# A change to a kernel

A Trainium2 kernel in raw Bass. Each change is traced through the code before it is run; then its result is given, and at the end why.

## The inputs

From the reference program:

~~~python
D_MODEL = 1024
BATCH = 1
SEQ = 2048
DEPTH = 1
DEC_BATCH = 1
DEC_SEQ = 32
PAST_LEN = 1024
CHUNK = 64
D_MIX = 2 * D_MODEL
N_MIX_GROUPS = 4
D_GROUP = D_MIX // N_MIX_GROUPS
CONV_W = 4
LRU_BLOCK = 64
LRU_BLOCKS = D_GROUP // LRU_BLOCK
LRU_C = 8.0
RWKV_HEAD = 64
RWKV_HEADS = D_GROUP // RWKV_HEAD
RWKV_RANK_W = 64
RWKV_RANK_A = 64
RWKV_SHIFT_W = 3 * D_GROUP + RWKV_RANK_W + RWKV_RANK_A
RWKV_DECAY_SCALE = 0.6065306597126334
RWKV_LN_EPS = 64e-5
SSD_HEAD = 64
SSD_HEADS = D_GROUP // SSD_HEAD
SSD_STATE = 64
SSD_GROUPS = 2
SSD_CONV_CH = D_GROUP + 2 * SSD_GROUPS * SSD_STATE
HGRN_HEADS = 8
HGRN_DK = D_GROUP // HGRN_HEADS
HGRN_DV = D_GROUP // HGRN_HEADS
MEM_LEN = 256
MEM_HEADS = 4
MEM_HEAD_DIM = D_MODEL // MEM_HEADS
NORM_EPS = 1e-6
SPLITS = (D_GROUP, D_GROUP, RWKV_SHIFT_W, D_GROUP, SSD_CONV_CH, SSD_HEADS, D_GROUP, D_GROUP, D_GROUP, D_GROUP, D_GROUP)
D_IN_PROJ = 8 * D_GROUP + RWKV_SHIFT_W + SSD_CONV_CH + SSD_HEADS
~~~

The reference program's inputs, by name, type and shape:

~~~text
x_prompt: float32 [1, 2048, 1024]
x_sample: float32 [1, 32, 1024]
state_lru_conv: float32 [1, 1, 3, 512]
state_lru_h: float32 [1, 1, 512]
state_rwkv_shift: float32 [1, 1, 1664]
state_rwkv_wkv: float32 [1, 1, 8, 64, 64]
state_ssd_conv: float32 [1, 1, 3, 768]
state_ssd_h: float32 [1, 1, 8, 64, 64]
state_hgrn_s: float32 [1, 1, 8, 64, 64]
cache_mem_k: float32 [1, 1, 256, 4, 256]
cache_mem_v: float32 [1, 1, 256, 4, 256]
mem_prompt: float32 [1, 256, 1024]
g_pre: float32 [1, 1024]
g_post: float32 [1, 1024]
g_pre_x: float32 [1, 1024]
g_post_x: float32 [1, 1024]
w_in: float32 [1, 1024, 6536]
w_out: float32 [1, 2048, 1024]
lru_conv_w: float32 [1, 4, 512]
lru_conv_b: float32 [1, 512]
lru_w_r: float32 [1, 8, 64, 64]
lru_b_r: float32 [1, 512]
lru_w_i: float32 [1, 8, 64, 64]
lru_b_i: float32 [1, 512]
lru_lambda: float32 [1, 512]
rwkv_mu: float32 [1, 1664]
rwkv_w0: float32 [1, 512]
rwkv_w_up: float32 [1, 64, 512]
rwkv_a0: float32 [1, 512]
rwkv_a_up: float32 [1, 64, 512]
rwkv_k_k: float32 [1, 512]
rwkv_k_a: float32 [1, 512]
rwkv_r_k: float32 [1, 8, 64]
rwkv_ln_g: float32 [1, 512]
rwkv_ln_b: float32 [1, 512]
ssd_conv_w: float32 [1, 4, 768]
ssd_conv_b: float32 [1, 768]
ssd_dt_bias: float32 [1, 8]
ssd_a_log: float32 [1, 8]
ssd_d: float32 [1, 8]
ssd_norm_g: float32 [1, 512]
hgrn_lb_logits: float32 [1, 512]
hgrn_norm_g: float32 [1, 512]
mem_g: float32 [1, 1024]
mem_w_q: float32 [1, 1024, 1024]
mem_w_k: float32 [1, 1024, 1024]
mem_w_v: float32 [1, 1024, 1024]
mem_w_o: float32 [1, 1024, 1024]
~~~

## The kernel

This version passes the check below. Parts that the changes do not touch are left out, as marked.

~~~python
from contextlib import ExitStack
import concourse.bass as bass
from concourse import mybir
F32 = mybir.dt.float32
F32R = mybir.dt.float32r
ALU = mybir.AluOpType
ACT = mybir.ActivationFunctionType
AX_X = mybir.AxisListType.X
P = 128
BANK = 512
D_MODEL = 1024
D_GROUP = 512
CONV_W = 4
HALO = CONV_W - 1
HEADS = 8
HEAD = 64
PAIRS = HEADS // 2
SUB = 32
MEM_LEN = 256
MEM_HEADS = 4
MEM_HEAD_DIM = D_MODEL // MEM_HEADS
# ... lines 22 to 26 left out
NORM_EPS = 1e-6
RWKV_LN_EPS = 64e-5
KT = D_MODEL // P
YT = D_MIX // P
XA, GA, PB, GB, XBC, Z, QD, FD, ID, GD, N_CH_TILES = 0, 4, 8, 21, 25, 31, 35, 39, 43, 47, 51
HK2, HQ2, HQ, HK = XA, GA, QD, FD
RHAT, KAPPA, BNEG, KHAT, RK, RW_V, N_PC_TILES = PB, PB + 4, 51, 55, 59, 63, 67
# ... lines 34 to 37 left out
        self.sem, self.names, self.base, self.seen = sem, table.setdefault(key, []), 1, []
        self.index = {n: k + 1 for k, n in enumerate(self.names)}
# ... lines 40 to 42 left out
        self.base, self.seen = i * len(self.names) + 1, []
# ... lines 44 to 47 left out
    def at(self, name, ago=0):
# ... lines 49 to 53 left out
def load_ln_and_exp(nc, act):
    act.add_instruction(mybir.InstLoadActFuncSet(name=nc.get_next_instruction_name(), act_func_set_id=6,
                                                 engine=mybir.EngineType.Activation, ins=[], outs=[]))
def bc(ap, dim, n):
    v = ap.unsqueeze(dim)
    shape = list(v.shape)
    shape[dim] = n
    return v.broadcast_to(shape)
def next_place(nc):
    return -(-nc.sbuf_base // 32) * 32
def placed(nc, name, shape, dtype, at):
    return nc.alloc_sbuf_tensor_at(name, shape, dtype, offset=at)
# ... lines 66 to 76 left out
def project_pass(nc, x_prompt, x_sample, g_pre, w_in, a, pc, dts, yt, h_ends, r_ends, state_in, states_out, TP, TS):
# ... lines 78 to 80 left out
    NT = TP // P
    LEAD = 4
    M_LAST = TP - (GROUPS - 1) * N
    assert GROUPS * N == TALL and LEAD + N <= BANK and TS <= P and 0 < M_LAST < N
    units = [("dt", Z)]
# ... lines 86 to 100 left out
    EDGES, OUTS, THS = 23, 7, 2
# ... lines 102 to 110 left out
        kind, n = units[u]
        if kind in has_edges:
# ... lines 113 to 118 left out
        if kind in has_tanh:
# ... lines 120 to 122 left out
        made = [(name, u, g) for name in {"dt": (), "conv": (), "forget": (), "query": ("hq", "hq2")}.get(kind, ("out",))]
# ... lines 124 to 146 left out
    with ExitStack() as ctx:
        def sb(name, shape, dtype=F32):
            return ctx.enter_context(nc.sbuf_tensor(f"in_{name}", shape, dtype))
        used = []
        def sem(name):
            used.append(ctx.enter_context(nc.semaphore(f"in_{name}")))
            return used[-1]
        ctx.enter_context(nc.allow_non_contiguous_dma(reason="states and vectors over channels, once"))
# ... lines 155 to 159 left out
        XB = 3
        x_in = [placed(nc, f"in_x_in{j}", [P, D_MODEL], F32, full_at + (2 + j) * KB4) for j in range(XB)]
        assert 5 * KB4 <= 4 * (2 * TALL + 1000)
        rstd = sb("rstd", [P, XB])
        eps = sb("eps", [P, 1])
        one = sb("one", [P, 1])
        tiny = sb("tiny", [P, 1])
        ident = sb("ident", [P, P])
# ... lines 168 to 207 left out
        first = sb("first", [P, N + SUB])
# ... lines 209 to 218 left out
        ps = ctx.enter_context(nc.psum_tensor("in_ps", [P, 8, BANK], F32))
        const_in, link_s, const_made, vectors_in = sem("const_in"), sem("link"), sem("const_made"), sem("vectors_in")
# ... lines 221 to 223 left out
        normed_at, turned, normed = sem("normed_at"), sem("turned"), sem("normed")
# ... lines 225 to 229 left out
        stored = [sem(f"stored{j}") for j in range(OUTS)]
# ... lines 231 to 245 left out
        block = ctx.enter_context(nc.Block())
# ... lines 247 to 256 left out
        vectors = [(lru_b[:, 0, :], col(a["lru_b_r"])), (lru_b[:, 1, :], col(a["lru_b_i"])), (lam[:, :], col(a["lru_lambda"])),
                   (lru_h0[:, :], lru_h_of(state_in)),
                   (rw_b[:, 0, :], col(a["rwkv_w0"])), (rw_b[:, 1, :], col(a["rwkv_a0"])),
                   (rw_vec[:, 0, :], col(a["rwkv_k_k"])), (rw_vec[:, 1, :], col(a["rwkv_k_a"])),
                   (rw_vec[:, 3, :], col(a["rwkv_r_k"].rearrange("a h k -> a (h k)"))),
                   (dt_par[:, 0, :], a["ssd_dt_bias"].broadcast_to([P, HEADS])),
# ... lines 263 to 370 left out
            def link(ins):
                count[0] += 1
                ins.then_inc(link_s, 1)
                pool.wait_ge(link_s, count[0])
# ... lines 375 to 598 left out
        def _(vec):
            MUL, ADD, SUBTRACT = ALU.mult, ALU.add, ALU.subtract
# ... lines 601 to 635 left out
                def link(ins):
                    n_sp[0] += 1
                    ins.then_inc(sp_vec, 1)
                    vec.wait_ge(sp_vec, n_sp[0])
# ... lines 640 to 783 left out
                def link(ins):
                    n[0] += 1
                    ins.then_inc(dt_copied_parts, 1)
                    vec.wait_ge(dt_copied_parts, n[0])
# ... lines 788 to 1060 left out
    def sb(name, shape):
        return ctx.enter_context(nc.sbuf_tensor(f"{tag}_{name}", shape, F32))
    c = {
        "ident": sb("ident", [P, P]),
# ... lines 1065 to 1082 left out
def fill_masks(pool, link, c, L):
    half = [slice(0, 64), slice(64, 128)]
    link(pool.memset(c["ones"][:, :], 1.0 / 512))
    link(pool.memset(c["headones"][:, :], 0.0))
    link(pool.memset(c["headmean"][:, :], 0.0))
# ... lines 1088 to 1096 stand in the diff
    link(pool.memset(c["causal"][:, :, :], 1.0))
    link(pool.memset(c["subcausal"][:, :], 1.0))
# ... lines 1099 to 1106 left out
    for a in half:
        for k, base in ((0, -1), (1, 0)):
# ... lines 1109 to 1112 left out
        link(pool.affine_select(out=v, in_=v, compare_op=ALU.is_ge, fill=0.0, base=0,
                                pattern=[[1, L]], channel_multiplier=-1))
# ... lines 1115 to 1119 left out
        link(pool.affine_select(out=v, in_=v, compare_op=ALU.not_equal, fill=1.0, base=0,
                                pattern=[[-1, L]], channel_multiplier=1))
        for n in c["levels"]:
# ... lines 1123 to 1125 left out
            link(pool.affine_select(out=v, in_=v, compare_op=ALU.is_ge, fill=0.0, base=n - 1,
                                    pattern=[[2 * n, L // (2 * n)], [0, 2 * n]], channel_multiplier=-1))
        v = c["low1"][a, :].rearrange("p (b r) -> p b r", r=2)
        link(pool.affine_select(out=v, in_=v, compare_op=ALU.is_equal, fill=0.0, base=-1,
                                pattern=[[-2, L // 2], [0, 2]], channel_multiplier=1))
class MixerConstants:
    def __init__(self, nc, ctx, w, L, state_in):
        def sb(name, shape):
            return ctx.enter_context(nc.sbuf_tensor(f"mixc_{name}", shape, F32))
        self.L = L
        self.masks = make_masks(nc, ctx, L, "mixc")
        self.kvec = sb("kvec", [P, 3, 4])
        self.gains = sb("gains", [P, 2, 4])
        self.eps = sb("eps", [P, 3])
# ... lines 1140 to 1145 stand in the diff
        self.loads = [
            (self.kvec[:, 0, :], col(w["rwkv_ln_g"])), (self.kvec[:, 1, :], col(w["rwkv_ln_b"])),
            (self.gains[:, 0, :], col(w["ssd_norm_g"])), (self.gains[:, 1, :], col(w["hgrn_norm_g"])),
# ... lines 1149 to 1152 left out
        self.loads += state_views(state_in, self.hg_sample, self.turn)
    def load(self, sync):
        for dst, src in self.loads:
            sync.dma_start(dst, src).then_inc(self.loaded, 16)
# ... lines 1157 to 1162 stand in the diff
    halves = [slice(0, 64), slice(64, 128)]
    out = [(hg[:, :, :], s["hgrn_s"].rearrange("a b (q h) k v -> (h k) (a b q) v", h=2))]
    for h in range(2):
        wk = s["wkv"].rearrange("a b (q h) v k -> h v (a b q) k", h=2)
        out.append((turned[halves[h], 0, :, :], wk[h, :, :, :]))
# ... lines 1168 to 1174 stand in the diff
    halves = [slice(0, 64), slice(64, 128)]
    hrows = [slice(0, L), slice(64, 64 + L)]
    with ExitStack() as ctx:
        def sb(name, shape):
            return ctx.enter_context(nc.sbuf_tensor(f"{tag}_{name}", shape, F32))
        def sem(name):
            return ctx.enter_context(nc.semaphore(f"{tag}_{name}"))
        ctx.enter_context(nc.allow_non_contiguous_dma(reason="vectors over channels, one value per partition, once"))
        c, kvec, gains, eps = constants.masks, constants.kvec, constants.gains, constants.eps
        ps = ctx.enter_context(nc.psum_tensor(f"{tag}_ps", [P, 8, BANK], F32))
# ... lines 1185 to 1211 left out
        bv = by_channel("bv")
# ... lines 1213 to 1224 left out
        hv_tok, hk_key, hs_mid = (of_heads(n, HEAD) for n in ("hv_tok", "hk_key", "hs_mid"))
# ... lines 1226 to 1231 stand in the diff
        states_stored = sem("states_stored")
# ... lines 1233 to 1237 left out
        states_set, turn_pe = sem("states_set"), sem("turn_pe")
# ... lines 1239 to 1256 left out
        block = ctx.enter_context(nc.Block())
# ... lines 1258 to 1281 left out
        def _(sync):
# ... lines 1283 to 1289 left out
            def load(i, j, n):
                cols = bass.ds(i * TT, TT)
                of = lambda t, n: pc[t:t + n, :, cols].rearrange("t p m -> p t m")
                chunks = h_ends[:, :, bass.ds(i * NCH, NCH), :].rearrange("q p c b -> p q c b")
                parts = ((gate_io[j][:, 4:8, :], of(Z, 4)), (hg_in[j][:, 8:20, :], of(QD, 12)), (hg_in[j][:, 0:8, :], of(HK2, 8)),
                         (ends[j][:, :, :, :], chunks), (gate_io[j][:, 0:4, :], of(GB, 4)), (gate_io[j][:, 8:12, :], of(GD, 4)))
                one_by_one(parts, loaded[j], n * 16 * LOADS)
# ... lines 1297 to 1311 left out
            def one_by_one(parts, arrived, first):
                for d, (dst, src) in enumerate(parts):
                    if d:
                        sync.wait_ge(arrived, first + 16 * d)
                        settle()
                    sync.dma_start(dst, src).then_inc(arrived, 16)
            def settle():
                sync.sem_inc(waits_met, 1)
            def store(i, j):
# ... lines 1321 to 1324 left out
                sync.dma_start(yt[0][4:YT, :, bass.ds(i * TT, TT)].rearrange("t p m -> p t m"),
                               gate_io[j][:, :, :]).then_inc(stored, 16)
            def tile(n, j):
# ... lines 1328 to 1333 left out
                store(i, j)
# ... lines 1335 to 1344 stand in the diff
            i = PROMPT - NB
            at_tile(i)
            sync.wait_ge(padded, 7)
            sample_in()
# ... lines 1349 to 1354 stand in the diff
            store(i, i % NB)
            n_out = 0
            for k, (s, state, turned) in enumerate(zip(states_out, states, turns)):
                sync.wait_ge(turned_out, 2 * k + 2)
                for src, dst in state_views(s, state[2], turned):
                    n_out += 1
                    sync.dma_start(dst, src).then_inc(states_stored, 16)
            sync.wait_ge(states_stored, 16 * n_out)
            sync.wait_ge(stored, 16 * PROMPT)
            sync.wait_ge(lru_in, 16)
            sync.wait_ge(ahead_in, 16 * len(ahead))
        def chunk(ap, k):
# ... lines 1367 to 1372 stand in the diff
                pool.wait_ge(*steps.last())
# ... lines 1374 to 1422 left out
            g_f.start(pool)
# ... lines 1424 to 1431 stand in the diff
                act.activation(o, x, fn, scale=scale, **k).then_inc(*a_s.did(name))
# ... lines 1433 to 1450 left out
            def front_norm_ln():
                act.wait_ge(*pe_f.at("yc_ms"))
                f(rms[:, :], ps[:, 0, 0:TT], ACT.Ln, "yc_ln", bias=eps[:, 1:2])
            def front_norm_exp():
# ... lines 1455 to 1465 stand in the diff
                    for k in range(NCH):
                        act.wait_ge(*pe_s.at(f"tu{m}_{k}"))
                        for r in rows:
                            b(tu_inv[r, k, first:2, :, :].rearrange("p a q t -> p (a q t)"), ps[r, 1 + k, first * 4 * L:8 * L],
# ... lines 1470 to 1507 left out
                b(yb2[:, :, w], yb2[:, :, w], ACT.Exp, "yb_rstd", -0.5)
            a_s.start(act)
            a_f.start(act)
# ... lines 1511 to 1518 stand in the diff
            def settle():
                pe.sem_inc(waits_met, 1)
            def tile_of(b, n=4):
                return ps[:, b, 0:n * TT].rearrange("p (q t) -> p q t", q=n)
            def flat(x):
                return x[:, :, :].rearrange("p a b -> p (a b)")
            def turn_states(src_of, bank):
                for k in range(2):
                    for h in halves:
# ... lines 1528 to 1535 stand in the diff
                    pe.wait_ge(*a_s.at(f"hk_key{rows[-1].start}"))
# ... lines 1537 to 1541 left out
            def front_cb(j):
                pe.wait_ge(*v_f.at("seg"))
                settle()
                mm(ps[0:TT, 0, 0:TT], xbc[j][halves[0], 4, :], xbc[j][halves[0], 5, :]).then_inc(*pe_f.did("cb0"))
                pe.wait_ge(*pe_f.last())
                settle()
                mm(ps[0:TT, 0, TT:2 * TT], xbc[j][halves[1], 4, :], xbc[j][halves[1], 5, :]).then_inc(*pe_f.did("cb"))
            def front_x_tok(j, prev):
# ... lines 1550 to 1555 left out
                pe.transpose(ps[0:TT, 0, 0:P], xbc[j][:, 4, :], ident[:, :]).then_inc(*pe_f.did("x_tok"))
# ... lines 1557 to 1574 left out
            def front_norm():
                pe.wait_ge(*a_f.at("yc_square"))
                settle()
                for t in range(4):
# ... lines 1579 to 1593 stand in the diff
                        hh, q = h % 2, h // 2
                        last = mm(ps[hrows[hh], o, (k * PAIRS + q) * width:(k * PAIRS + q + 1) * width],
# ... lines 1596 to 1631 left out
            def body(j, n, more, state, coming):
# ... lines 1633 to 1778 left out
                mm(tile_of(7)[:, :, w], c["headmean"][:, :], yd2[:, :, w]).then_inc(*pe_s.did("yd_ms"))
                pe.wait_ge(*a_s.at("yb_copy"))
                settle()
                mm(tile_of(2)[:, :, w], c["headmean"][:, :], yb[:, :, w]).then_inc(*pe_s.did("yb_mean"))
# ... lines 1783 to 1787 left out
                mm(tile_of(2)[:, :, w], c["headmean"][:, :], yb2[:, :, w]).then_inc(*pe_s.did("yb_var"))
# ... lines 1789 to 1793 left out
        @block.vector
        def _(vec):
            count = [0]
            def link(ins):
# ... lines 1798 to 1810 stand in the diff
                def tt(o, a, b, op, name):
                    vec.tensor_tensor(o, a, b, op).then_inc(*steps.did(name))
                def ts(o, a, s1, s2, op0, op1, name):
# ... lines 1814 to 1818 left out
                def scan(o, a, b, name):
                    flat = [x.rearrange("p a t -> p (a t)") if len(x.shape) == 3 else x for x in (o, a, b)]
                    vec.tensor_tensor_scan(*flat, 0.0, MUL, ADD).then_inc(*steps.did(name))
# ... lines 1822 to 1824 left out
            def four(b):
                return ps[:, b, 0:4 * TT].rearrange("p (q t) -> p q t", q=4)
# ... lines 1827 to 2033 left out
            v_s.iteration(TILES)
# ... lines 2035 to 2206 stand in the diff
        def sb(name, shape, dtype=F32):
            return ctx.enter_context(nc.sbuf_tensor(f"mixo_{name}", shape, dtype))
        def sem(name):
            return ctx.enter_context(nc.semaphore(f"mixo_{name}"))
# ... lines 2211 to 2224 left out
        ident = sb("ident", [P, P])
        small = sb("small", [P, 4])
        assert next_place(nc) <= w_at
        eps = sb("eps", [P, 1])
        ps = ctx.enter_context(nc.psum_tensor("mixo_ps", [P, 8, BANK], F32))
# ... lines 2230 to 2237 left out
        stored = [sem(f"stored{j}") for j in range(2)]
        waits_met = sem("waits_met")
        x_s_in, link_s, fold_made = sem("x_s_in"), sem("link"), sem("fold_made")
        raw_read, part_made, folded = sem("raw_read"), sem("part_made"), sem("folded")
        root_s, root_s_made, made_s, stored_s = sem("root_s"), sem("root_s_made"), sem("made_s"), sem("stored_s")
        block = ctx.enter_context(nc.Block())
# ... lines 2244 to 2248 left out
        def _(sync):
            def load_y(i, j):
                sync.dma_start(y_in[j][:, :, :], yt[:, :, bass.ds(i * P, P)].rearrange("t p m -> p t m")).then_inc(y_loaded[j], 16)
            def load_x(i, j):
                sync.dma_start(x_in[j][:, :], x[0][0, bass.ds(i * P, P), :]).then_inc(x_loaded[j], 16)
            def store(i, j):
                sync.wait_ge(hx_made, i + 1)
                sync.sem_inc(waits_met, 1)
                sync.dma_start(x1_out[0][bass.ds(i * P, P), :], x1[j][:, :]).then_inc(stored[j], 16)
                sync.dma_start(hx_out[0][bass.ds(i * P, P), :], hx[j][:, :]).then_inc(stored[j], 16)
            for j in range(2):
                load_y(j, j)
                load_x(j, j)
            sync.dma_start(gain[:, :], g_post.broadcast_to([P, D_MODEL])).then_inc(gain_in, 16)
            sync.dma_start(x_s[:, :], x[1][0, :, :]).then_inc(x_s_in, 16)
            with sync.Fori(0, TILES // 2 - 1) as n:
                for j in range(2):
                    i = 2 * n + j
                    sync.wait_ge(mixed, i + 1)
                    sync.sem_inc(waits_met, 1)
                    load_y(i + 2, j)
                    sync.wait_ge(x1_made, i + 1)
                    sync.sem_inc(waits_met, 1)
                    load_x(i + 2, j)
                    store(i, j)
            sync.wait_ge(made_s, 3)
            sync.dma_start(x1_out[1][:, :], x_s[:, :]).then_inc(stored_s, 16)
            sync.dma_start(hx_out[1][:, :], part[0:TS, :]).then_inc(stored_s, 16)
            for j in range(2):
                store(TILES - 2 + j, j)
            sync.wait_ge(stored_s, 32)
            for j in range(2):
                sync.wait_ge(stored[j], 32 * (TILES // 2))
        @block.gpsimd
        def _(pool):
            count = [0]
            def link(ins):
                count[0] += 1
                ins.then_inc(link_s, 1)
                pool.wait_ge(link_s, count[0])
            pool.memset(eps[:, :], NORM_EPS).then_inc(eps_made, 1)
            link(pool.memset(ident[:, :], 0.0))
            link(pool.affine_select(out=ident[:, :], in_=ident[:, :], compare_op=ALU.not_equal, fill=1.0,
                                    base=0, pattern=[[-1, P]], channel_multiplier=1))
            for q in range(P // TS):
                r = slice(q * TS, (q + 1) * TS)
                link(pool.tensor_copy(fold[r, :], ident[r, r]))
            pool.sem_inc(fold_made, 1)
# ... lines 2297 to 2407 left out
def cross_pass(nc, T, TS, hx_src, x1_src, y, g_post_x, qk, vo, g_pre_x, w_q, w_o, cache_k, cache_v):
    TILES = T // P
    MT = MEM_LEN // P
    GROUPS = P // TS
    HALF = KT // 2
# ... lines 2413 to 2418 left out
        def sb(name, shape, dtype=F32):
            return ctx.enter_context(nc.sbuf_tensor(f"att_{name}", shape, dtype))
        def sem(name):
            return ctx.enter_context(nc.semaphore(f"att_{name}"))
        ctx.enter_context(nc.allow_non_contiguous_dma(reason="a vector over channels, once"))
# ... lines 2424 to 2437 left out
        eps = sb("eps", [P, 1])
        ident = sb("ident", [P, P])
        fold = sb("fold", [P, TS])
        ring = sb("ring", [P, HALF, D_MODEL])
# ... lines 2442 to 2455 left out
        ps = ctx.enter_context(nc.psum_tensor("att_ps", [P, 8, BANK], F32))
        sample_in, ring_in = sem("sample_in"), sem("ring_in")
        staged, taken = sem("staged"), sem("taken")
# ... lines 2459 to 2461 left out
        link_s, const_made, gain_in = sem("link"), sem("const_made"), sem("gain_in")
# ... lines 2463 to 2468 left out
        inverted, normed = sem("inverted"), sem("normed")
        p_turned, p_high, p_split = sem("p_turned"), sem("p_high"), sem("p_split")
        attended, root_link, rooted = sem("attended"), sem("root_link"), sem("rooted")
        gained, made = sem("gained"), sem("made")
        stored = [sem(f"stored{j}") for j in range(2)]
        waits_met = sem("waits_met")
        block = ctx.enter_context(nc.Block())
# ... lines 2476 to 2545 left out
        def _(pool):
            count = [0]
            def link(ins):
                count[0] += 1
                ins.then_inc(link_s, 1)
                pool.wait_ge(link_s, count[0])
            link(pool.memset(eps[:, :], NORM_EPS))
            link(pool.memset(ident[:, :], 0.0))
            link(pool.affine_select(out=ident[:, :], in_=ident[:, :], compare_op=ALU.not_equal, fill=1.0,
                                    base=0, pattern=[[-1, P]], channel_multiplier=1))
            for h in range(GROUPS):
                r = slice(h * TS, (h + 1) * TS)
                link(pool.tensor_copy(fold[r, :], ident[r, r]))
            pool.sem_inc(const_made, 1)
# ... lines 2560 to 2787 left out
def hybrid_stream_encoder_step(nc, a, outs):
    (y_prompt, y_sample, lru_conv_p, lru_conv_s, lru_h_p, lru_h_s, shift_p, shift_s, wkv_p, wkv_s,
     ssd_conv_p, ssd_conv_s, ssd_h_p, ssd_h_s, hgrn_p, hgrn_s, mem_k, mem_v) = outs
    TP, TS = a["x_prompt"].shape[1], a["x_sample"].shape[1]
    def scratch(name, shape):
        return nc.dram_tensor(name, shape, F32, kind="Internal").ap()
    tokens = (TP, TS)
    pc = scratch("pc", [N_PC_TILES, P, TP + TS])
    h_ends = scratch("h_ends", [4, P, TP // 64 + 1, 2])
    r_ends = scratch("r_ends", [4, P, TP // 64 + 1])
    dts = [scratch(f"dts{g}", [t, 3, HEADS]) for g, t in enumerate(tokens)]
    yt = [scratch(f"yt{g}", [YT, P, t]) for g, t in enumerate(tokens)]
    qk = scratch("qk", [KT, P, D_MODEL])
    vo = scratch("vo", [KT, P, D_MODEL])
# ... lines 2802 to 2804 left out
    prompt_out = dict(zip(names, (lru_conv_p, lru_h_p, shift_p, wkv_p, ssd_conv_p, ssd_h_p, hgrn_p)))
    sample_out = dict(zip(names, (lru_conv_s, lru_h_s, shift_s, wkv_s, ssd_conv_s, ssd_h_s, hgrn_s)))
    over = project_pass(nc, a["x_prompt"], a["x_sample"], a["g_pre"], a["w_in"], a, pc, dts, yt, h_ends, r_ends, sample_in, (prompt_out, sample_out), TP, TS)
    w_at = 229344 - 4 * YT * D_MODEL
    with ExitStack() as outer:
# ... lines 2810 to 2821 stand in the diff
        hx_sample = scratch("hx_sample", [TS, D_MODEL])
        out_pass(nc, TP, TS, yt[0], (a["x_prompt"], a["x_sample"]), (x1, x1_sample), (hx, hx_sample), a["g_post"], w_out, w_at, ahead_in, gate_io0)
    cross_pass(nc, TP, TS, (hx, hx_sample), (x1, x1_sample), (y_prompt, y_sample), a["g_post_x"], qk, vo,
# ... lines 2825 to 2851 left out
~~~

## The check

Each version is built for the chip and then run in the instruction-level simulator with its race detector on. The run must end, and the outputs must be finite and agree with the reference within bounds. A version can fail by a data race, a semaphore race, a deadlock, NaN or inf, wrong values, a read of memory that it has not written, or a refusal by the build. The simulator fills memory that was never written with NaN and refuses most reads of bytes that still belong to an earlier tile. The race detector takes semaphore waits and drains, with what follows from them, as order. Queue order serves between TensorE's matmuls and transposes, except in the row-tile case below; on another engine it does not order a compute instruction's write after an earlier compute instruction's read, whatever the distance. It also counts as data races, when nothing orders them, two engines on one PSUM bank and 32-partition quadrant, reads included; two matmuls from different row tiles of one tiling mode into one bank and quadrant; and two Pool instructions in which different Q7 cores both read or both write the same 16 partitions, the cores being counted from each operand's start partition. A wait on an engine's compute instruction covers its earlier compute instructions. Most reads of SBUF or PSUM bytes last written under another tensor's name are refused, padding included.

## Change 1, to the kernel above

~~~diff
--- before.py
+++ after.py
@@ -1088,9 +1088,6 @@
     for a in half:
         link(pool.memset(c["headones"][a, a], 1.0))
         link(pool.memset(c["headmean"][a, a], 1.0 / 64))
-    link(pool.memset(c["ident"][:, :], 0.0))
-    link(pool.affine_select(out=c["ident"][:, :], in_=c["ident"][:, :], compare_op=ALU.not_equal,
-                            fill=1.0, base=0, pattern=[[-1, P]], channel_multiplier=1))
     link(pool.memset(c["triu"][:, :], 1.0))
     link(pool.affine_select(out=c["triu"][:, :], in_=c["triu"][:, :], compare_op=ALU.is_ge,
                             fill=0.0, base=0, pattern=[[1, P]], channel_multiplier=-1))
@@ -1140,6 +1137,7 @@
         self.turn = sb("turn", [P, 2, PAIRS, HEAD])
         self.hg_sample = sb("hg_sample", [P, PAIRS, HEAD])
         self.made = ctx.enter_context(nc.semaphore("mixc_made"))
+        self.ident_made = ctx.enter_context(nc.semaphore("mixc_ident_made"))
         self.loaded = ctx.enter_context(nc.semaphore("mixc_loaded"))
         col = lambda v: v.rearrange("a (t p) -> p (a t)", p=P)
         halves = [slice(0, 64), slice(64, 128)]
@@ -1157,6 +1155,11 @@
     def make(self, pool, link):
         for k, e in enumerate((1e-12, NORM_EPS, RWKV_LN_EPS)):
             link(pool.memset(self.eps[:, k:k + 1], e))
+        ident = self.masks["ident"]
+        link(pool.memset(ident[:, :], 0.0))
+        link(pool.affine_select(out=ident[:, :], in_=ident[:, :], compare_op=ALU.not_equal,
+                                fill=1.0, base=0, pattern=[[-1, P]], channel_multiplier=1))
+        pool.sem_inc(self.ident_made, 1)
         fill_masks(pool, link, self.masks, self.L)
         pool.sem_inc(self.made, 1)
 def state_views(s, hg, turned):
@@ -1168,7 +1171,8 @@
         sh = s["ssd_h"].rearrange("a b h p n -> p (a b h) n")
         out.append((turned[halves[h], 1, :, :], sh[:, 4 * h:4 * h + 4, :]))
     return out
-def mixer_pass(nc, tag, T, TS, TT, L, pc, h_ends, r_ends, dts, yt, constants, states_out, ahead, ahead_in, top, gate_io0):
+def mixer_pass(nc, tag, T, TS, TT, L, pc, h_ends, r_ends, dts, yt, constants, states_out, ahead, ahead_in, top, gate_io0,
+               over, mem_prompt, mem_weights, mem_gains, mem_out, folded):
     NCH, NSUB = TT // L, L // SUB
     NB = 2
     rows = [slice(0, P)]
@@ -1226,6 +1230,32 @@
         yd, yd2 = by_channel("yd"), by_channel("yd2")
         turns = [seg[:, 0:4, :].rearrange("p a (b v) -> p (a b) v", v=HEAD).rearrange("p (k q) v -> p k q v", k=2), constants.turn]
         assert next_place(nc) <= top, next_place(nc)
+        MT = MEM_LEN // P
+        memT = placed(nc, f"{tag}_memT", [P, KT, MEM_LEN], F32, top)
+        wqT = [placed(nc, f"{tag}_wqT{j}", [P, KT, P], F32, top + 4 * j * KT * P) for j in range(2)]
+        kvT = placed(nc, f"{tag}_kvT", [P, 2, KT, MEM_LEN], F32, top + 4 * KT * MEM_LEN)
+        ring = placed(nc, f"{tag}_ring", [P, KT, D_MODEL], F32, top + 12 * KT * MEM_LEN)
+        stage = placed(nc, f"{tag}_stage", [P, 2, D_MODEL], F32, top + 12 * KT * MEM_LEN + 4 * KT * D_MODEL)
+        mem_gain = [bv[:, 0, KT * k:KT * k + KT] for k in range(2)]
+        mem_rstd = bv[:, 1, 0:MT]
+        mem_in, mem_link, mem_scaled = sem("mem_in"), sem("mem_link"), sem("mem_scaled")
+        slot_in = [sem(f"slot_in{c}") for c in range(KT)]
+        slots_read, filled, emptied = sem("slots_read"), sem("filled"), sem("emptied")
+        staged_out = [sem(f"staged_out{j}") for j in range(2)]
+        pool_link = sem("pool_link")
+        units = [("memT", m, half) for m in range(MT) for half in range(2)]
+        units += [("kv", (0, m), half) for m in range(MT) for half in range(2)]
+        units += [("kvT", (0, 0), 0), ("kvT", (0, 0), 1), ("kv", (1, 0), 0), ("kvT", (0, 1), 0), ("kvT", (0, 1), 1),
+                  ("kv", (1, 0), 1), ("kv", (1, 1), 0), ("kvT", (1, 0), 0), ("kvT", (1, 0), 1), ("kv", (1, 1), 1),
+                  ("wqT", 0, 0), ("wqT", 0, 1), ("kvT", (1, 1), 0), ("kvT", (1, 1), 1)]
+        for t in range(1, KT):
+            units += [("wqT", t, 0), ("wqT", t, 1), ("qk", t - 1, 0), ("qk", t - 1, 1)]
+        units += [("qk", KT - 1, 0), ("qk", KT - 1, 1)]
+        units += [("vo", t, half) for t in range(KT) for half in range(2)]
+        unit_at = {u: n for n, u in enumerate(units)}
+        staged = [("kv", (a, m)) for a in range(2) for m in range(MT)] + [("qk", t) for t in range(KT)] + [("vo", t) for t in range(KT)]
+        UNIT_BANKS = (1, 2)
+        first_of = lambda kind, what: unit_at[kind, what, 0]
         in_loaded = [sem(f"in_loaded{j}") for j in range(NB)]
         loaded = [sem(f"loaded{j}") for j in range(NB)]
         stored = sem("stored")
@@ -1335,10 +1365,30 @@
                 sync.wait_ge(stored, i * 16 + 16)
                 settle()
                 load(i + 2, j, n + 1)
+            def load_slot(use, c):
+                if use == 3:
+                    sync.wait_ge(filled, unit_at["wqT", c, 1] + 1)
+                elif use and c == KT - 1:
+                    sync.wait_ge(filled, unit_at["kv", (use - 1, MT - 1), 1] + 1)
+                elif use:
+                    sync.wait_ge(slots_read, (KT - 1) * (use - 1) + c + 1)
+                sync.dma_start(ring[:, c, :], mem_weights[use][0, c * P:(c + 1) * P, :]).then_inc(slot_in[c], 16)
+            sync.sem_clear(range(over[0].num, over[-1].num + 1))
+            sync.dma_start(stage[:, :, :], mem_prompt[0, :, :].rearrange("(m p) d -> p m d", p=P)).then_inc(mem_in, 16)
+            for dst, g in zip(mem_gain, mem_gains):
+                sync.dma_start(dst, g.rearrange("a (k p) -> p (a k)", p=P)).then_inc(mem_in, 16)
+            for c in range(KT):
+                load_slot(0, c)
+            constants.load(sync)
             load_in(0, 0, 0)
             load(0, 0, 0)
+            for c in range(KT):
+                load_slot(1, c)
             load_in(1, 1, 0)
             load(1, 1, 0)
+            for use in (2, 3):
+                for c in range(KT):
+                    load_slot(use, c)
             with sync.Fori(0, PROMPT // NB - 1) as n:
                 for j in range(NB):
                     tile(n, j)
@@ -1349,6 +1399,8 @@
             store(i, i % NB)
             sync.wait_ge(stored, 16 * (i + 1))
             sample_rest()
+            for j in range(2):
+                sync.wait_ge(staged_out[j], 16 * (len(staged) // 2))
             one_by_one(ahead, ahead_in, 0)
             i = PROMPT - 1
             at_tile(i)
@@ -1367,6 +1419,12 @@
             return ap[..., k * L:(k + 1) * L]
         @block.gpsimd
         def _(pool):
+            made = [0]
+            def link(ins):
+                made[0] += 1
+                ins.then_inc(pool_link, 1)
+                pool.wait_ge(pool_link, made[0])
+            constants.make(pool, link)
             pool.wait_ge(constants.loaded, 16 * len(constants.loads))
             def mul(steps, o, a, b, name, op=ALU.mult):
                 pool.tensor_tensor(o, a, b, op).then_inc(*steps.did(name))
@@ -1424,8 +1482,46 @@
             each_tile(pool, front, body, pads)
         @block.scalar
         def _(act):
-            act.wait_ge(constants.made, 1)
             load_ln_and_exp(nc, act)
+            def memory(first, count):
+                for n in range(first, first + count):
+                    name, k, half = units[n]
+                    src = ps[:, UNIT_BANKS[n % 2], :]
+                    of = lambda x: x.rearrange("p (k t) -> p k t", t=P)
+                    act.wait_ge(filled, n + 1)
+                    if name == "memT":
+                        for c in range(4 * half, 4 * half + 4):
+                            last = act.activation(memT[:, c, k * P:(k + 1) * P], of(src)[:, c % 4, :], ACT.Identity, scale=mem_gain[0][:, c:c + 1])
+                    elif name == "kvT":
+                        a, m = k
+                        last = act.activation(kvT[:, a, 4 * half:4 * half + 4, m * P:(m + 1) * P], of(src), ACT.Copy)
+                    elif name == "wqT":
+                        last = act.activation(wqT[k % 2][:, 4 * half:4 * half + 4, :], of(src), ACT.Copy)
+                    else:
+                        o = staged.index((name, k))
+                        if o < 2:
+                            act.wait_ge(filled, first_of("kv", (0, 0)))
+                        else:
+                            act.wait_ge(staged_out[o % 2], 16 * (o // 2))
+                        dst = stage[:, o % 2, half * BANK:(half + 1) * BANK]
+                        if name == "qk":
+                            last = act.activation(dst, src, ACT.Identity, scale=mem_gain[1][:, k:k + 1])
+                        else:
+                            last = act.activation(dst, src, ACT.Copy)
+                    last.then_inc(emptied, 1)
+                    if name in ("kv", "qk", "vo") and half:
+                        act.wait_ge(emptied, n + 1)
+                        dst = folded[0][k, :, :] if name == "qk" else folded[1][k, :, :] if name == "vo" else \
+                            mem_out[k[0]][0, 0].rearrange("(m p) h d -> p m (h d)", p=P)[:, k[1], :]
+                        act.dma_start(dst, stage[:, o % 2, :]).then_inc(staged_out[o % 2], 16)
+            act.wait_ge(mem_in, 48)
+            for m in range(MT):
+                act.activation(kvT[:, m, 0:4, :].rearrange("p k t -> p (k t)"), stage[:, m, :], ACT.Square, accum_out=mem_rstd[:, m:m + 1]).then_inc(mem_link, 1)
+            act.wait_ge(constants.ident_made, 1)
+            act.wait_ge(mem_link, MT)
+            act.activation(mem_rstd, mem_rstd, ACT.Ln, scale=1.0 / D_MODEL, bias=eps[:, 1:2]).then_inc(mem_link, 1)
+            act.wait_ge(mem_link, MT + 1)
+            act.activation(mem_rstd, mem_rstd, ACT.Exp, scale=-0.5).then_inc(mem_link, 1)
             def f(o, x, fn, name, scale=1.0, **k):
                 act.activation(o, x, fn, scale=scale, **k).then_inc(*a_f.did(name))
             def b(o, x, fn, name, scale=1.0, **k):
@@ -1455,11 +1551,17 @@
                 act.wait_ge(*a_f.last())
                 f(rms[:, :], rms[:, :], ACT.Exp, "yc_rms", -0.5)
             def front():
+                memory(0, 6)
+                act.wait_ge(constants.made, 1)
                 front_ssd()
+                memory(6, 2)
                 front_b_tok()
+                memory(8, 5)
                 front_square()
+                memory(13, 1)
                 front_norm_ln()
                 front_norm_exp()
+                memory(14, len(units) - 14)
             def body(j, n, more, now, coming):
                 def level(m):
                     first = 1 if m == c["levels"][-1] else 0
@@ -1511,8 +1613,6 @@
             each_tile(act, front, body)
         @block.tensor
         def _(pe):
-            pe.wait_ge(constants.made, 1)
-            pe.wait_ge(constants.loaded, 16 * len(constants.loads))
             ident = c["ident"]
             def mm(o, a, b, start=True, stop=True):
                 return pe.matmul(o, a, b, start=start, stop=stop)
@@ -1528,8 +1628,49 @@
                         for q in range(PAIRS):
                             last = mm(ps[h, bank + k, q * HEAD:(q + 1) * HEAD], src_of(k)[h, q, :], ident[h, h])
                 last.then_inc(turn_pe, 1)
-            turn_states(lambda k: constants.turn[:, k, :, :], 0)
-            pe.wait_ge(states_set, 1)
+            def memory(first, count):
+                for n in range(first, first + count):
+                    name, k, half = units[n]
+                    bank = UNIT_BANKS[n % 2]
+                    four = lambda t: ps[:, bank, (t % 4) * P:(t % 4 + 1) * P]
+                    ts = range(4 * half, 4 * half + 4)
+                    cols = slice(half * BANK, (half + 1) * BANK)
+                    if n >= 2:
+                        pe.wait_ge(emptied, n - 1)
+                    if name == "memT":
+                        pe.wait_ge(mem_scaled, k + 2)
+                        for t in ts:
+                            last = pe.transpose(four(t), stage[:, k, t * P:(t + 1) * P], ident[:, :])
+                    elif name == "kv":
+                        a, m = k
+                        pe.wait_ge(emptied, first_of("kv", (0, 0)))
+                        for t in range(KT):
+                            pe.wait_ge(slot_in[t], 16 * (a + 1))
+                            last = mm(ps[:, bank, :], memT[:, t, m * P:(m + 1) * P], ring[:, t, cols], t == 0, t == KT - 1)
+                            if m == MT - 1 and half and t < KT - 1:
+                                last.then_inc(slots_read, 1)
+                    elif name == "kvT":
+                        a, m = k
+                        pe.wait_ge(emptied, unit_at["kv", k, half] + 1)
+                        for t in ts:
+                            last = pe.transpose(four(t), stage[:, staged.index(("kv", k)) % 2, t * P:(t + 1) * P], ident[:, :])
+                    elif name == "wqT":
+                        pe.wait_ge(slot_in[k], 16 * 3)
+                        for t in ts:
+                            last = pe.transpose(four(t), ring[:, k, t * P:(t + 1) * P], ident[:, :])
+                    elif name == "qk":
+                        pe.wait_ge(emptied, max(unit_at["wqT", k, half], unit_at["kvT", (0, MT - 1), half]) + 1)
+                        for h in range(2 * half, 2 * half + 2):
+                            for d in range(2):
+                                last = mm(ps[:, bank, (h % 2) * MEM_LEN:(h % 2 + 1) * MEM_LEN],
+                                          wqT[k % 2][:, 2 * h + d, :], kvT[:, 0, 2 * h + d, :], d == 0, d == 1)
+                    else:
+                        pe.wait_ge(emptied, unit_at["kvT", (1, MT - 1), 1] + 1)
+                        for d in range(2):
+                            t = 2 * (k // MT) + d
+                            pe.wait_ge(slot_in[t], 16 * 4)
+                            last = mm(ps[:, bank, :], kvT[:, 1, t, (k % MT) * P:(k % MT + 1) * P], ring[:, t, cols], d == 0, d == 1)
+                    last.then_inc(filled, 1)
             def front_sums(j, prev):
                 if prev:
                     pe.wait_ge(*v_s.at("att"))
@@ -1579,15 +1720,30 @@
                     last = mm(ps[:, 0, 0:TT], c["ones"][:, :], yc2[:, t, :], t == 0, t == 3)
                 last.then_inc(*pe_f.did("yc_ms"))
             def front():
+                pe.wait_ge(constants.ident_made, 1)
+                memory(0, 6)
+                pe.wait_ge(constants.made, 1)
+                pe.wait_ge(constants.loaded, 16 * len(constants.loads))
+                turn_states(lambda k: constants.turn[:, k, :, :], 3)
+                pe.wait_ge(states_set, 1)
                 in_ready(pe, 0, 0)
                 front_sums(0, False)
+                memory(6, 1)
                 front_cb(0)
+                memory(7, 1)
                 front_x_tok(0, False)
+                memory(8, 3)
                 front_ssd(0, prompt)
+                memory(11, 3)
                 front_norm()
+                memory(14, 1)
                 head_scores(0)
+                memory(15, 3)
                 head_level()
+                memory(18, 6)
                 head_nt(0)
+                memory(24, len(units) - 24)
+                pe.wait_ge(emptied, len(units))
             def by_head(o, left, right, width):
                 for k in range(NCH):
                     for h in range(HEADS):
@@ -1798,13 +1954,18 @@
                 count[0] += 1
                 ins.then_inc(vec_link, 1)
                 vec.wait_ge(vec_link, count[0])
+            vec.wait_ge(mem_in, 48)
+            vec.tensor_scalar(mem_gain[1], mem_gain[1], float(MEM_HEAD_DIM) ** -0.5, None, ALU.mult).then_inc(mem_scaled, 1)
+            vec.wait_ge(mem_link, MT + 2)
+            for m in range(MT):
+                vec.tensor_scalar(stage[:, m, :], stage[:, m, :], mem_rstd[:, m:m + 1], None, ALU.mult).then_inc(mem_scaled, 1)
             vec.wait_ge(constants.made, 1)
             vec.wait_ge(constants.loaded, 16 * len(constants.loads))
             for s in (prompt[0][0][:, :, :], prompt[1][:, :, :], prompt[2][:, :, :]):
                 link(vec.memset(s, 0.0))
             vec.wait_ge(turn_pe, 1)
             for k, s in enumerate((sample[0][0], sample[1])):
-                link(vec.tensor_copy(s[:, :, :].rearrange("p q v -> p (q v)"), ps[:, k, 0:4 * HEAD]))
+                link(vec.tensor_copy(s[:, :, :].rearrange("p q v -> p (q v)"), ps[:, 3 + k, 0:4 * HEAD]))
             vec.sem_inc(states_set, 1)
             MUL, ADD, SUBTRACT = ALU.mult, ALU.add, ALU.subtract
             def makers(steps):
@@ -2035,172 +2196,6 @@
             vec.wait_ge(*v_s.before())
             v_l.iteration(PROMPT)
             finish(PROMPT % NB, valid(False))
-def memory_pass(nc, mem_prompt, mem_g, w_k, w_v, w_q, w_o, g_pre_x, mem_k, mem_v, qk, vo, over, mixer_constants):
-    MT = MEM_LEN // P
-    with ExitStack() as ctx:
-        def sb(name, shape):
-            return ctx.enter_context(nc.sbuf_tensor(f"mem_{name}", shape, F32))
-        def sem(name):
-            return ctx.enter_context(nc.semaphore(f"mem_{name}"))
-        ctx.enter_context(nc.allow_non_contiguous_dma(reason="vectors over channels, once"))
-        wq = sb("wq", [P, KT, D_MODEL])
-        wqT = sb("wqT", [P, KT, D_MODEL])
-        wo_at = next_place(nc)
-        w_half = [[sb(f"w_half{a}{j}", [P, KT, BANK]) for j in range(2)] for a in range(2)]
-        wo = placed(nc, "mem_wo", [P, KT, D_MODEL], F32, wo_at)
-        mem = sb("mem", [P, MT, D_MODEL])
-        memT = sb("memT", [P, KT, MEM_LEN])
-        kv = sb("kv", [P, 2, MT, D_MODEL])
-        kvT = sb("kvT", [P, 2, KT, MEM_LEN])
-        out = [sb(f"out{j}", [P, D_MODEL]) for j in range(2)]
-        gains = sb("gains", [P, 2, KT])
-        rstd = sb("rstd", [P, MT])
-        eps = sb("eps", [P, 1])
-        ident = sb("ident", [P, P])
-        ps = ctx.enter_context(nc.psum_tensor("mem_ps", [P, 8, BANK], F32))
-        loaded, wo_in = sem("loaded"), sem("wo_in")
-        wq_in = [sem(f"wq_in{k}") for k in range(KT)]
-        half_in = [[sem(f"half_in{a}{j}") for j in range(2)] for a in range(2)]
-        link_s, const_made, act_link = sem("link"), sem("const_made"), sem("act_link")
-        normed, filled, emptied = sem("normed"), sem("filled"), sem("emptied")
-        kv_stored, stored = sem("kv_stored"), [sem(f"stored{j}") for j in range(2)]
-        block = ctx.enter_context(nc.Block())
-        fills = [("wqT", k) for k in range(KT)]
-        fills += [("memT", m) for m in range(MT)]
-        fills += [("kv", (a, m)) for a in range(2) for m in range(MT)]
-        fills += [("kvT", (a, m)) for a in range(2) for m in range(MT)]
-        fills += [("qk", k) for k in range(KT)]
-        fills += [("vo", k) for k in range(KT)]
-        at = {f: n for n, f in enumerate(fills)}
-        pair = lambda n: slice(2 * (n % 4), 2 * (n % 4) + 2)
-        n_out = {}
-        for f in fills:
-            if f[0] in ("qk", "vo"):
-                n_out[f] = len(n_out)
-        @block.sync
-        def _(sync):
-            sync.sem_clear(range(over[0].num, over[-1].num + 1))
-            sync.dma_start(mem[:, :, :], mem_prompt[0, :, :].rearrange("(m p) d -> p m d", p=P)).then_inc(loaded, 16)
-            sync.dma_start(gains[:, 0, :], mem_g.rearrange("a (k p) -> p (a k)", p=P)).then_inc(loaded, 16)
-            sync.dma_start(gains[:, 1, :], g_pre_x.rearrange("a (k p) -> p (a k)", p=P)).then_inc(loaded, 16)
-            rows_of = lambda w: w[0, :, :].rearrange("(k p) n -> p k n", p=P)
-            for k in range(KT):
-                sync.dma_start(wq[:, k, :], w_q[0, k * P:(k + 1) * P, :]).then_inc(wq_in[k], 16)
-            for a, w in enumerate((w_k, w_v)):
-                for half in range(2):
-                    sync.dma_start(w_half[a][half][:, :, :], rows_of(w)[:, :, half * BANK:(half + 1) * BANK]).then_inc(half_in[a][half], 16)
-            mixer_constants.load(sync)
-            sync.wait_ge(filled, at[("kv", (0, MT - 1))] + 1)
-            sync.dma_start(wo[:, :, :], rows_of(w_o)).then_inc(wo_in, 16)
-            sync.wait_ge(emptied, at[("kv", (1, MT - 1))] + 1)
-            for a, dst in enumerate((mem_k, mem_v)):
-                sync.dma_start(dst[0, 0].rearrange("(m p) h d -> p m (h d)", p=P), kv[:, a, :, :]).then_inc(kv_stored, 16)
-            sync.wait_ge(kv_stored, 32)
-        @block.gpsimd
-        def _(pool):
-            count = [0]
-            def link(ins):
-                count[0] += 1
-                ins.then_inc(link_s, 1)
-                pool.wait_ge(link_s, count[0])
-            link(pool.memset(eps[:, :], NORM_EPS))
-            link(pool.memset(ident[:, :], 0.0))
-            link(pool.affine_select(out=ident[:, :], in_=ident[:, :], compare_op=ALU.not_equal, fill=1.0,
-                                    base=0, pattern=[[-1, P]], channel_multiplier=1))
-            pool.sem_inc(const_made, 1)
-            mixer_constants.make(pool, link)
-            for f, n in n_out.items():
-                name, k = f
-                pool.wait_ge(emptied, at[f] + 1)
-                dst = qk if name == "qk" else vo
-                pool.dma_start(dst[k, :, :], out[n % 2][:, :]).then_inc(stored[n % 2], 16)
-            for j in range(2):
-                pool.wait_ge(stored[j], 16 * (len(n_out) // 2))
-        @block.scalar
-        def _(act):
-            load_ln_and_exp(nc, act)
-            act.wait_ge(const_made, 1)
-            act.wait_ge(loaded, 48)
-            for m in range(MT):
-                act.activation(out[m][:, :], mem[:, m, :], ACT.Square, accum_out=rstd[:, m:m + 1]).then_inc(act_link, 1)
-            act.wait_ge(act_link, MT)
-            act.activation(rstd[:, :], rstd[:, :], ACT.Ln, scale=1.0 / D_MODEL, bias=eps[:, :]).then_inc(act_link, 1)
-            act.wait_ge(act_link, MT + 1)
-            act.activation(rstd[:, :], rstd[:, :], ACT.Exp, scale=-0.5).then_inc(act_link, 1)
-        @block.vector
-        def _(vec):
-            for n, (name, k) in enumerate(fills):
-                if n == KT // 2:
-                    vec.wait_ge(act_link, MT + 2)
-                    for m in range(MT):
-                        vec.tensor_scalar(mem[:, m, :], mem[:, m, :], rstd[:, m:m + 1], None, ALU.mult).then_inc(normed, 1)
-                vec.wait_ge(filled, n + 1)
-                b = ps[:, pair(n), :]
-                turned = b.rearrange("p b (k t) -> p (b k) t", t=P)
-                flat = b.rearrange("p b t -> p (b t)")
-                if name == "memT":
-                    ins = vec.tensor_tensor(memT[:, :, k * P:(k + 1) * P], turned, bc(gains[:, 0, :], 2, P), ALU.mult)
-                elif name == "kv":
-                    ins = vec.tensor_copy(kv[:, k[0], k[1], :], flat)
-                elif name == "wqT":
-                    ins = vec.tensor_copy(wqT[:, :, k * P:(k + 1) * P], turned)
-                elif name == "kvT":
-                    ins = vec.tensor_copy(kvT[:, k[0], :, k[1] * P:(k[1] + 1) * P], turned)
-                else:
-                    o = n_out[(name, k)]
-                    vec.wait_ge(stored[o % 2], 16 * (o // 2))
-                    if name == "qk":
-                        ins = vec.tensor_scalar(out[o % 2][:, :], flat, gains[:, 1, k:k + 1],
-                                                float(MEM_HEAD_DIM) ** -0.5, ALU.mult, ALU.mult)
-                    else:
-                        ins = vec.tensor_copy(out[o % 2][:, :], flat)
-                ins.then_inc(emptied, 1)
-        @block.tensor
-        def _(pe):
-            pe.wait_ge(const_made, 1)
-            for n, (name, k) in enumerate(fills):
-                b = ps[:, pair(n), :]
-                cols = lambda c: b[:, c // 4, (c % 4) * P:(c % 4 + 1) * P]
-                if n >= 4:
-                    pe.wait_ge(emptied, n - 3)
-                if name == "memT":
-                    pe.wait_ge(normed, k + 1)
-                    for c in range(KT):
-                        last = pe.transpose(cols(c), mem[:, k, c * P:(c + 1) * P], ident[:, :])
-                elif name == "kv":
-                    a, m = k
-                    pe.wait_ge(emptied, at[("memT", MT - 1)] + 1)
-                    for half in range(2):
-                        pe.wait_ge(half_in[a][half], 16)
-                        for c in range(KT):
-                            last = pe.matmul(b[:, half, :], memT[:, c, m * P:(m + 1) * P], w_half[a][half][:, c, :],
-                                             start=c == 0, stop=c == KT - 1)
-                elif name == "wqT":
-                    pe.wait_ge(wq_in[k], 16)
-                    for c in range(KT):
-                        last = pe.transpose(cols(c), wq[:, k, c * P:(c + 1) * P], ident[:, :])
-                elif name == "kvT":
-                    a, m = k
-                    pe.wait_ge(emptied, at[("kv", (1, MT - 1))] + 1)
-                    for c in range(KT):
-                        last = pe.transpose(cols(c), kv[:, a, m, c * P:(c + 1) * P], ident[:, :])
-                elif name == "qk":
-                    c = k
-                    pe.wait_ge(emptied, at[("kvT", (1, MT - 1))] + 1)
-                    for h in range(MEM_HEADS):
-                        for d in range(2):
-                            last = pe.matmul(b[:, h // 2, (h % 2) * MEM_LEN:(h % 2 + 1) * MEM_LEN],
-                                             wqT[:, 2 * h + d, c * P:(c + 1) * P], kvT[:, 0, 2 * h + d, :],
-                                             start=d == 0, stop=d == 1)
-                else:
-                    c = k
-                    pe.wait_ge(wo_in, 16)
-                    for half in range(2):
-                        for d in range(2):
-                            t = 2 * (c // MT) + d
-                            last = pe.matmul(b[:, half, :], kvT[:, 1, t, (c % MT) * P:(c % MT + 1) * P],
-                                             wo[:, t, half * BANK:(half + 1) * BANK], start=d == 0, stop=d == 1)
-                last.then_inc(filled, 1)
 def out_pass(nc, T, TS, yt, x, x1_out, hx_out, g_post, w_raw, w_at, w_in, y_s):
     TILES = T // P
     with ExitStack() as ctx:
@@ -2810,12 +2805,11 @@
         gate_io0 = outer.enter_context(nc.sbuf_tensor("gate_io0", [P, 12, P], F32))
         with ExitStack() as ctx:
             constants = MixerConstants(nc, ctx, a, 64, sample_in)
-            memory_pass(nc, a["mem_prompt"], a["mem_g"], a["mem_w_k"], a["mem_w_v"], a["mem_w_q"], a["mem_w_o"],
-                        a["g_pre_x"], mem_k, mem_v, qk, vo, over, constants)
             w_out = placed(nc, "w_out_sb", [P, YT, D_MODEL], F32, w_at)
             ahead_in = nc.alloc_semaphore("ahead_in")
             ahead = [(w_out[:, k, :], a["w_out"][0, k * P:(k + 1) * P, :]) for k in range(YT)]
-            mixer_pass(nc, "mixp", TP, TS, P, 64, pc, h_ends, r_ends, dts, yt, constants, (prompt_out, sample_out), ahead, ahead_in, w_at, gate_io0)
+            mixer_pass(nc, "mixp", TP, TS, P, 64, pc, h_ends, r_ends, dts, yt, constants, (prompt_out, sample_out), ahead, ahead_in, w_at, gate_io0,
+                       over, a["mem_prompt"], (a["mem_w_k"], a["mem_w_v"], a["mem_w_q"], a["mem_w_o"]), (a["mem_g"], a["g_pre_x"]), (mem_k, mem_v), (qk, vo))
         x1 = scratch("x1", [TP, D_MODEL])
         hx = scratch("hx", [TP, D_MODEL])
         x1_sample = scratch("x1_sample", [TS, D_MODEL])
~~~

### Trace

1. Hunks in order.
- `fill_masks`: drops the ident memset and select.
- `MixerConstants`: adds semaphore `ident_made`; `make` writes `eps`, then `ident`, increments `ident_made`, then makes the masks and `made`.
- `mixer_pass` signature: takes `over` and the memory operands.
- Buffers: `memT`, `wqT`, `kvT`, `ring`, `stage` placed at `top`; gains and rstd inside `bv`; 17 new semaphores; `units`; PSUM banks 1 and 2.
- sync: `sem_clear` of `over`, memory loads, `load_slot`, constants load, waits on `staged_out` before `ahead`.
- gpsimd: `constants.make`. scalar: `memory`, rstd chain. tensor: `memory`, `turn_states` to bank 3. vector: scaling, copies from bank `3 + k`.
- `memory_pass` removed; call updated.

2. Space. `w_at` = 229344 - 65536 = 163808. memT takes 8192 bytes from +0. wqT0 and wqT1 take 4096 each from +0 and +4096. kvT takes 16384 from +8192, ending at +24576 = 12·8·256. ring takes 32768 to +57344, and stage 8192 to +65536. The last byte ends at 229344, where `w_out` already ended. The retained `assert next_place(nc) <= top` guards the lower side.

3. Unit numbers. memT is 0-3, kv(0,m) 4-7, kvT(0,0) 8-9, kv(1,0)h0 10, kvT(0,1) 11-12, kv(1,0)h1 13, kv(1,1)h0 14, kvT(1,0) 15-16, kv(1,1)h1 17, wqT0 18-19, kvT(1,1) 20-21, wqT1 22-23, qk0 24-25. wqT7 is 46-47, qk6 48-49, qk7 50-51, vo 52-67. The total is 68. The PE runs 6+1+1+3+3+1+3+6+44 = 68; ScalarE runs 6+2+5+1+54 = 68.

4. Is the start-up ordered? `act.wait_ge(mem_in, 48)` needs all three DMAs. The squares write kvT and the accumulator; Ln waits `mem_link` 2 and `ident_made`, which follows the linked eps memsets. `eps[:, 1:2]` is NORM_EPS. Exp waits 3. VectorE waits 4, then scales stage, giving `mem_scaled` 2 and 3; PE waits `k + 2`. The gain increment is the first, so `mem_gain[1]` is covered for the later qk reads through `filled`. No same-engine read is left without a semaphore.

5. Are the two banks handed over correctly? Unit n waits `emptied >= n - 1`, so unit n-2 has been read from that bank. ScalarE waits `filled >= n + 1`. PE completes matmuls in order, so the increment on `last` covers the unit. The two qk groups in one bank run one after the other; the second start clears bits, not data, as the Trainium skill's PSUM page says. At the end PE waits `emptied >= 68` before the body uses banks 1 and 2 (`ps[r, 1 + k, ...]`).

6. ring. Uses of slot c: `slots_read` gets seven increments in unit 7 and seven in unit 17. For use 1, c=0 waits 1 and c=6 waits 7; c=7 waits `filled` 8. For use 2, c=0 waits 8, c=6 waits 14, and c=7 waits 18. For use 3, c waits wqT c half 1: 20 for c=0, 48 for c=7. Each `slot_in[c]` has one DMA in flight, and the PE has met the prior value before the next is issued. Waits 16, 32, 48, 64 are unambiguous.

7. stage. kv(0,0) writes slot 0 at unit 4 after all memT transposes. kv(1,0) starts at unit 10, after kvT(0,0) (8-9), and waits `staged_out[0] >= 16`. kv(1,1) starts at 14, after kvT(0,1) (11-12), with `staged_out[1] >= 16`. qk0 has o=4, waits 32, and comes after kvT(1,0) at 16. qk1 comes after kvT(1,1) at 21. The last, o=19, waits 144. Each DMA follows `act.wait_ge(emptied, n + 1)`, so both halves have landed. Ten per parity gives 160, matching sync's final wait.

8. wqT lies over memT. Its last memT read is unit 17; ScalarE writes wqT0 only at `filled` 19. wqT2 (26-27) overwrites wqT0 after qk0 (25) is filled. Every chunk read by a qk half is written under the wqT name first: chunks 4·half to 4·half+3, guarded by the `max(...)` wait, which also covers kvT(0,1). vo reads t = 2(k//2)+d, at most 7, after kvT(1,1).

9. Can the engines lock? Sync issues tile 0 loads before waiting on `slots_read`, so PE's tile 0 front can reach unit 7. Unit 6 needs `emptied` 5 and unit 7 needs 6, both met by `memory(0, 6)`. Unit 10 needs `emptied` 9, which ScalarE gives only after `front_b_tok`; its source is likely the `x_tok` transpose of `xbc[j][:, 4, :]`, the B tile, which PE issues before unit 8. Unit 13 needs 12, available from `memory(8, 5)` before `front_square`. Unit 14 needs 13, again from that call. Unit 15 needs 14, from `memory(13, 1)`, which precedes the norm. Units 16 on need ScalarE's last call, after `front_norm_exp`, whose matmul came before. Unit 18 needs use 2, which sync issues after tile 1's loads. The bodies of `front_b_tok` and the head functions are left out, so their waits cannot all be closed.

10. `turn_states` now writes banks 3 and 4; VectorE reads `3 + k` and raises `states_set`, which PE waits on. `turn_states` therefore shares no bank with units 5 or 6. The banks used by the omitted `front_sums`, `front_ssd`, `head_*` are not printed.

11. `bv` holds the gains until unit 51. Who else writes bv? Its writers are left out. PE's body starts after 68 units, and ScalarE's too, but a Pool or VectorE body write without dependence on them would clobber `mem_gain[1]`. The printed lines show no such write, and this stays open.

12. `sem_clear` of `over` now runs in the mixer block. If a mixer semaphore shared a number with `over`, the clear would race. The old memory block did the same with its own semaphores right after project_pass, and the mixer set starts from that place with 17 additions against the removed memory set. The allocator is not printed; no collision is shown.

13. w_out overlays everything at `top`. The `ahead` DMAs follow the `staged_out` waits, which imply `emptied` 68, all PE reads and all stage DMAs. `qk` and `vo` are thus stored before the block ends.

14. Operands. ScalarE reads PSUM fp32 with `[P,1]` scales; shapes are [P,4,128] both sides. The DMA source is stage in SBUF. Constants: VectorE and PE wait on `made` and `loaded` and Pool makes them itself; ScalarE waits `made` after unit 5.

15. Weighing: every printed handover closes. The riskiest new access is the reuse of ring, memT and stage at `top` under the w_out loads, closed by `sync.wait_ge(staged_out[j], 16 * (len(staged) // 2))`. The remaining doubts are the unprinted bv writers and the front bank use, either of which would appear as a data race. The forecast is a pass, with a data race as the main alternative.

Verdict before the run: it passes the check (chance of passing: 66 in 100).

### Result

The version passed the check. It also gave the right result on a Trainium2 chip.

## Why change 1 passed

A near version failed with a semaphore race:

~~~text
SemaphoreRace: SP (I-9353) waits for semaphore $197 mixp_slots_read >= 1, which can be met by PE (I-10982) (incremented it to 1) and also by PE (I-10997) (incremented it to 8): on hardware the wait may pass after either.
~~~

From that version to this one:

~~~diff
--- before.py
+++ after.py
@@ -1367,6 +1367,10 @@
                 load(i + 2, j, n + 1)
             def load_slot(use, c):
-                if use:
-                    sync.wait_ge(slots_read, KT * (use - 1) + c + 1)
+                if use == 3:
+                    sync.wait_ge(filled, unit_at["wqT", c, 1] + 1)
+                elif use and c == KT - 1:
+                    sync.wait_ge(filled, unit_at["kv", (use - 1, MT - 1), 1] + 1)
+                elif use:
+                    sync.wait_ge(slots_read, (KT - 1) * (use - 1) + c + 1)
                 sync.dma_start(ring[:, c, :], mem_weights[use][0, c * P:(c + 1) * P, :]).then_inc(slot_in[c], 16)
             sync.sem_clear(range(over[0].num, over[-1].num + 1))
@@ -1646,6 +1650,4 @@
                             if m == MT - 1 and half and t < KT - 1:
                                 last.then_inc(slots_read, 1)
-                        if m == MT - 1 and half:
-                            pe.sem_inc(slots_read, 1)
                     elif name == "kvT":
                         a, m = k
@@ -1670,7 +1672,4 @@
                             last = mm(ps[:, bank, :], kvT[:, 1, t, (k % MT) * P:(k % MT + 1) * P], ring[:, t, cols], d == 0, d == 1)
                     last.then_inc(filled, 1)
-                    if name == "wqT" and half:
-                        pe.wait_ge(filled, n + 1)
-                        pe.sem_inc(slots_read, 1)
             def front_sums(j, prev):
                 if prev:
~~~

The easiest place to break is the refill of `ring` while PE still reads it. In the passing version every printed `slots_read` increment sits on a matmul: `if m == MT - 1 and half and t < KT - 1: last.then_inc(slots_read, 1)`. That gives seven in unit 7 and seven in unit 17. The Trainium skill's TensorE page says matmuls complete in program order, so value c+1 means the matmul of chunk c is done. Chunk 7 waits on `filled` 8 or 18, and use 3 on `filled` from 20 (c=0) to 48 (c=7); `filled` too rises on matmuls and transposes.

The near version raised the eighth count of unit 7 by a bare `pe.sem_inc(slots_read, 1)`. The message says SP's wait for `mixp_slots_read >= 1` can be met by I-10982 (to 1) and by I-10997 (to 8). Eight is seven matmuls plus that increment, so I-10997 is likely it. The skill's PSUM page gives the rule: a sequencer instruction waits only for dispatch of earlier work, so its increment can land first, and slot 0 could be reloaded while chunk 0 is still read. The `wqT` increment removed beside it followed a wait on `filled`, which ordered it after the matmuls counted before it. Harm on a chip from the near version: not run.

The trace in hindsight. Step 6 carried the forecast: its values 1 to 7, 8, 8 to 14, 18, 20 and 48 recount correctly. It called the `slot_in` waits unambiguous but never asked which instruction raises `slots_read`, the point where the near version failed; step 5 held the needed fact, that matmuls complete in order.

Step 14 is false: "shapes are [P,4,128] both sides". That holds for `kvT` and `wqT` units; a `memT` activation is [P,128], and `kv`, `qk` and `vo` are [P,512].

Steps 9, 10 and 11 rested on left-out lines (`front_b_tok`, the front's banks, the writers of `bv`), and step 12 on an unprinted allocator. In the simulator the pass settles these: no deadlock, bank conflict or race was reported. The chip run shows only a right result.

To carry over. When a change counts buffer reads on a semaphore, check that each TensorE increment sits on the reading matmul or transpose or a later one, or follows a wait for its completion or a drain, since a bare `sem_inc` on that queue without such a wait or drain can overtake them and meet an earlier wait.
